# A change to a kernel

A Trainium2 kernel in raw Bass. Each change is traced through the code before it is run; then its result is given, and at the end why.

## The inputs

From the reference program:

~~~python
D_MODEL = 1024
BATCH = 1
SEQ = 256
DEPTH = 2
DEC_BATCH = 8
DEC_SEQ = 8
PAST_LEN = 2048
PAGE_SIZE = 128
HEAD_DIM = 64
N_HEADS = 8
N_KV_HEADS = 2
GROUP = N_HEADS // N_KV_HEADS
ATTN_DIM = N_HEADS * HEAD_DIM
KV_DIM = N_KV_HEADS * HEAD_DIM
WINDOW = 128
ATTN_SCALE = HEAD_DIM ** -0.5
CONV_DIM = 256
CONV_WIDTH = 3
N_MEM = 256
MEM_HEADS = 4
MEM_DIM = MEM_HEADS * HEAD_DIM
N_BRANCH = 3
IN_DIM = ATTN_DIM + 2 * KV_DIM + 3 * CONV_DIM + MEM_DIM + N_BRANCH * D_MODEL
D_FF = 2816
N_EXPERTS = 8
TOP_K = 2
N_DENSE = (DEPTH + 1) // 2
N_MOE = DEPTH // 2
ALPHA = (2 * DEPTH) ** 0.25
BETA = (8 * DEPTH) ** -0.25
LN_EPS = 1e-5
kernel_name = "hybrid_swa_sink_shortconv_memxattn_moe_deepnorm_step"
~~~

The reference program's inputs, by name, type and shape:

~~~text
x_prompt: float32 [1, 256, 1024]
x_sample: float32 [8, 8, 1024]
mem_prompt: float32 [1, 256, 1024]
cache_win_k: float32 [2, 8, 128, 2, 64]
cache_win_v: float32 [2, 8, 128, 2, 64]
cache_conv: float32 [2, 8, 2, 256]
cache_mem_k: float32 [2, 8, 256, 4, 64]
cache_mem_v: float32 [2, 8, 256, 4, 64]
w_in: float32 [2, 1024, 4864]
conv_w: float32 [2, 3, 256]
sink: float32 [2, 8]
p_attn: float32 [2, 512, 1024]
p_conv: float32 [2, 256, 1024]
p_mem: float32 [2, 256, 1024]
w_o: float32 [2, 1024, 1024]
w_mem_k: float32 [2, 1024, 256]
w_mem_v: float32 [2, 1024, 256]
ln1_g: float32 [2, 1024]
ln1_b: float32 [2, 1024]
ln2_g: float32 [2, 1024]
ln2_b: float32 [2, 1024]
ffn_w_gate: float32 [1, 1024, 2816]
ffn_w_up: float32 [1, 1024, 2816]
ffn_w_down: float32 [1, 2816, 1024]
router_w: float32 [1, 1024, 8]
router_b: float32 [1, 8]
exp_w_gate: float32 [1, 8, 1024, 2816]
exp_w_up: float32 [1, 8, 1024, 2816]
exp_w_down: float32 [1, 8, 2816, 1024]
~~~

## The kernel

This version passes the check below. Parts that the changes do not touch are left out, as marked.

~~~python
from contextlib import ExitStack
import concourse.bass as bass
from concourse import mybir
F32 = mybir.dt.float32
F32R = mybir.dt.float32r
BF16 = mybir.dt.bfloat16
I32 = mybir.dt.int32
U32 = mybir.dt.uint32
ALU = mybir.AluOpType
ACT = mybir.ActivationFunctionType
AX = mybir.AxisListType.X
P = 128
D = 1024
KD = D // P
NP = 256
NB = 8
TS = 8
NS = NB * TS
T = NP + NS
HD = 64
NEG = -1.0e30
SCALE = HD ** -0.5
ALPHA = 4 ** 0.25
EPS = 1e-5
FF = 2816
NBLK = FF // 256
KF = FF // P
DOWN_K = ((0, 8), (8, 16), (16, KF))
# ... lines 29 to 40 left out
TILES = ((0, 128), (128, 128), (256, 64))
# ... lines 42 to 59 left out
        at, width = HIDDEN[h]
# ... lines 61 to 111 left out
    after = {0: [], 1: [("event", "memk", 0, 0)], 3: []}
# ... lines 113 to 124 left out
        after[w].sort(key=lambda x: 3 if x[0] == "event" and x[1] != "probs" else order[x[0]])
# ... lines 126 to 153 left out
def build_trunk(nc, A, O):
    with ExitStack() as ctx:
# ... lines 156 to 171 left out
        def sem(name):
            return ctx.enter_context(nc.semaphore(name))
# ... lines 174 to 180 left out
        ident = take("ident", [P, P])
        mean_of_at = place["at"]
        mean_of = take("mean_of", [P, P])
# ... lines 184 to 189 left out
        small = take("small", [P, 64])
        eps = take("eps", [P, 1])
        rb = take("rb", [NE, 1])
        std_at = place["at"]
        std = take("std", [P, T])
# ... lines 195 to 211 left out
        qT = take("qT", [P, 4, NP])
        qS = take("qS", [P, NB, 4, TS])
        qmT = take("qmT", [P, 2, NP])
        qm_diag = take("qm_diag", [P, 2, NB, 32])
        kvT = take("kvT", [P, 2, T])
        uext = take("uext", [P, 2, NP + 2 + NB * (TS + 2)])
# ... lines 218 to 236 left out
        xstage = at("xstage", [P, 3, D], F32, mix_at)
        mstage = at("mstage", [P, 2, D], F32, mix_at + 12288)
        mTh = at("mTh", [P, KD, NP], F32R, oah_at)
        mTl = at("mTl", [P, KD, NP], F32R, oah_at + 8192)
        mtok = at("mtok", [P, 2, 2, 256], F32, mix_at + 36864)
        vstage = at("vstage", [76, P], F32, mix_at + 40960)
        hTh = at("hTh", [P, 22, T], F32R, mix_at)
        hTl = at("hTl", [P, 22, T], F32R, mix_at + 4 * 22 * T)
        silu = at("silu", [P, 2, 2, T], F32, mix_at + 8 * 22 * T)
        hfull = at("hfull", [P, 2, 2, T], F32, mix_at + 8 * 22 * T + 16 * T)
# ... lines 247 to 256 stand in the diff
        xtokl = take("xtokl", [P, 2, D], F32R)
        xsam = take("xsam", [P, D], F32R)
        xel = take("xel", [P, KD, 2 * P], F32R)
        acc = take("acc", [P, 3, D])
        heh = take("heh", [P, 14, P], F32R)
# ... lines 262 to 264 left out
        ygh = take("ygh", [P, 2, D], F32R)
        ygl = take("ygl", [P, 2, D], F32R)
# ... lines 267 to 271 left out
        pair = take("pair", [P, 3, 4])
# ... lines 273 to 294 left out
        yraw = [nc.alloc_sbuf_tensor_at(f"yraw{j}", [P, D], F32, offset=ygh_at + 4 * D * j) for j in range(2)]
        place_tmp, place_row, share = top[:, :, 0:2], top[:, :, 2:4], top[:, :, 4:6]
        place_idx, token_idx, rank_e, limit = topi[:, :, 0:2], topi[:, :, 2:4], chosen, cnt[:, 0:1]
        row_at = [rows_at + 4 * D * i for i in range(5)] + [rows_at]
        rows = [nc.alloc_sbuf_tensor_at(f"rows{i}", [P, D], F32, offset=o) for i, o in enumerate(row_at)]
        slots_in = [nc.alloc_sbuf_tensor_at(f"slots_in{j}", [P, D], F32, offset=rows_at + 4 * D * j) for j in range(2)]
        ybuf = nc.dram_tensor("ybuf", (ROUNDS * NE * P, D), F32).ap()
# ... lines 302 to 304 left out
        yout = at("yout", [P, 3, D], F32, scratch_at)
        junk = at("junk", [P, 3, D], F32, scratch_at + 4 * 3 * D)
# ... lines 307 to 311 left out
        zeros = at("zeros", [P, UNIT], F32, mem_kT_at)
        gain = at("gain", [P, D], F32, ring_at + 4 * UNIT)
        shift = at("shift", [P, D], F32, ring_at + 4 * UNIT + 4 * D)
        low_moe = low + [at(f"low{s}", [P, UNIT], F32R, ext_at + 4 * UNIT * (s - RING))
                         for s in range(RING, RING_MOE)]
# ... lines 317 to 324 stand in the diff
        lo_done = sem("lo_done")
        unit_done = sem("unit_done")
        zeroed = sem("zeroed")
        ld_x = [sem(f"ld_x{t}") for t in range(3)]
# ... lines 329 to 369 left out
        first_cp = sem("first_cp")
        shifted = sem("shifted")
        centered_late = sem("centered_late")
        x_full = sem("x_full")
        ahead = sem("ahead")
        summed = sem("summed")
        sq_summed = sem("sq_summed")
        mean_mm = sem("mean_mm")
        mean_cp = sem("mean_cp")
# ... lines 379 to 385 stand in the diff
        rstd_done = sem("rstd_done")
        normed = sem("normed")
        xh_done = sem("xh_done")
        x_new = sem("x_new")
# ... lines 390 to 399 left out
        rt_diff = sem("rt_diff")
        rt_exp = sem("rt_exp")
# ... lines 402 to 448 left out
        START = [(bank, k % 3, 4 * (k // 3)) for k, bank in enumerate((2, 3, 4, 5, 6, 7))]
        START += [(bank, k // 2, 4 * (k % 2)) for k, bank in enumerate((4, 5, 6, 7))]
# ... lines 451 to 483 left out
        def unit_source(u):
# ... lines 485 to 502 left out
            k0, k1 = DOWN_K[i % 3]
# ... lines 504 to 507 left out
        def _(sp):
# ... lines 509 to 533 left out
            def expert_unit(e, m):
                unit = EXPERT[m % NX]
                s = (m + MOE_FIRST) % RING_MOE
                if unit[0] == "d":
                    i = unit[1]
                    src = A["exp_w_down"][0][expert(e), 256 * i:256 * i + 256, :]
                    sp.dma_start(tiled(raw_moe[s], D), src.rearrange("o (k p) n -> p (o k) n", p=P)).then_inc(ld[s], 16)
# ... lines 541 to 583 left out
            for buf, name in ((gain, "ln2_g"), (shift, "ln2_b")):
                sp.dma_start(buf[:, :], A[name][1:2, :].to_broadcast([P, D])).then_inc(ld_gb, 16)
            for t, (t0, tn) in enumerate(TILES):
                sp.wait_ge(fin_cp, t + 1)
                dst = (O["y_prompt"][0, t0:t0 + tn, :] if t < 2
# ... lines 589 to 592 left out
        def _(pool):
            steps = [0]
            def link(ins):
                steps[0] += 1
                ins.then_inc(pchain, 1)
                pool.wait_ge(pchain, steps[0])
            link(pool.memset(ident[:, :], 0.0))
            pool.affine_select(out=ident[:, :], in_=ident[:, :], compare_op=ALU.not_equal, fill=1.0,
                               base=0, pattern=[[-1, P]], channel_multiplier=1).then_inc(const, 1)
            pool.memset(mean_of[:, :], 1.0 / D).then_inc(const, 1)
# ... lines 603 to 607 left out
            pool.memset(eps[:, :], EPS).then_inc(const, 1)
# ... lines 609 to 612 left out
            for i, name in enumerate(("ln1_g", "ln1_b", "ln2_g", "ln2_b")):
# ... lines 614 to 627 left out
            for l in range(2):
                pool.dma_start(sink_p[:, l, :], A["sink"][l:l + 1, :].to_broadcast([P, 8])).then_inc(ld_const, 16)
                for kv in range(2):
                    for b in range(4):
                        pool.dma_start(
                            sink_s[32 * b:32 * b + 32, l, kv:kv + 1],
                            A["sink"][l, 4 * kv:4 * kv + 4].unsqueeze(1).to_broadcast([4, 8]).unsqueeze(2)
                        ).then_inc(ld_const, 16)
            for i, (buf, name) in enumerate(((mtok, "mem_k_prompt"), (mv, "mem_v_prompt"))):
# ... lines 637 to 641 left out
            def sums(L):
                st = stats[L % 2]
                for f in range(1, KD - 2):
                    if f == 1:
                        pool.wait_ge(shifted, 2 * L + 2)
                    else:
                        pool.wait_ge(resid, KD * L + f + 1)
                        pool.wait_ge(summed, 5 * L + f - 1)
                        pool.wait_ge(sq_summed, 5 * L + f - 1)
                    pool.tensor_tensor(st[:, S1, :], x[:, 0, :] if f == 1 else st[:, S1, :], x[:, f, :], ALU.add
                                       ).then_inc(summed, 1)
                    pool.wait_ge(squared, KD * L + f + 1)
                    pool.tensor_tensor(st[:, S2, :], st[:, SQ if f == 1 else S2, :], st[:, SQ + f % 2, :], ALU.add
# ... lines 655 to 661 stand in the diff
                if l == 1:
                    sums(1)
                    centre(1)
                    pool.wait_ge(unit_done, UNIT_OF[("fd", 0, NDOWN - 1)] + 1)
                    pool.memset(qm_diag[:, :, :, :], 0.0).then_inc(zeroed, 1)
# ... lines 667 to 682 left out
                for i, kind in enumerate("kv"):
# ... lines 684 to 720 left out
            link(pool.tensor_tensor(rb[:, :], rb[:, :], rb[:, :], ALU.subtract))
# ... lines 722 to 730 left out
            link(pool.tensor_tensor(rb[:, :], rb[:, :], rb[:, :], ALU.subtract))
            pool.wait_ge(xe_lo, loops * 4 + 12)
            link(pool.tensor_tensor(rb[:, :], rb[:, :], rb[:, :], ALU.subtract))
# ... lines 734 to 744 left out
        def _(act):
            def hi(n):
# ... lines 747 to 752 left out
                act.activation(high[n % HI_RING][:, columns(n)], raw[n % RING][:, columns(n)], ACT.Copy).then_inc(hi_done, 1)
            def hi_moe(step, m):
# ... lines 755 to 757 left out
                act.activation(high[(N_DENSE + m) % HI_RING][:, :], raw_moe[s][:, :], ACT.Copy).then_inc(hi_done, 1)
            def start_part(k):
                act.wait_ge(start_tr, k + 1)
                bank, t, f = START[k]
                t0, tn = TILES[t]
                src = ps[:, bank, :].rearrange("p (f t) -> p f t", t=P)[:, :, 0:tn]
                act.activation((xh if k < X_STARTS else mTh)[:, f:f + 4, t0:t0 + tn], src, ACT.Copy).then_inc(start_hi, 1)
            for h, done in ((0, first_hi), (1, hi_done)):
# ... lines 766 to 768 left out
                act.activation(high[0][:, HALVES[h]], raw[0][:, HALVES[h]], ACT.Copy).then_inc(done, 1)
            hi(1)
            act.wait_ge(const, CONSTS)
            def memory():
                for k in range(X_STARTS, len(START)):
                    start_part(k)
                for n, u in enumerate(MEM_UNITS):
                    hi(UNIT_OF[u] + AHEAD)
                    if n in (1, 2):
                        l = n - 1
                        act.wait_ge(mkT_tr, l + 1)
                        act.activation(mkT[:, l, :, :], ps[:, 4 + l, :].rearrange("p (a m) -> p a m", m=256),
                                       ACT.Copy).then_inc(mkT_cp, 1)
            def event_copy(l, e):
                kind, g, r = e
                act.wait_ge(tr_mm, l * N_EVENTS + EVENT_NO[e] + 1)
                if kind == "memk":
                    act.activation(mem_kT[:, 2 * r:2 * r + 2, :, :],
                                   ps_tr[:, :, :].rearrange("p b (a m) -> p b a m", m=256), ACT.Copy).then_inc(tr_cp, 1)
                elif kind == "kvtok":
# ... lines 789 to 792 left out
                    act.activation(uext[:, :, NP + 2:].rearrange("p f (b t) -> p f b t", t=TS + 2)[:, :, :, 0:2],
                                   ps_tr[:, 0, 384:416].rearrange("p (f b r) -> p f b r", f=2, r=2),
                                   ACT.Copy).then_inc(tr_cp, 1)
                elif kind == "conv":
                    act.activation(uout[:, :], ps_tr[0:18, 0, 0:256], ACT.Copy).then_inc(tr_cp, 1)
                elif kind == "wink":
                    act.activation(win_kT[:, :, :], ps_tr[:, :, :].rearrange("p b (s m) -> p (b s) m", m=P),
                                   ACT.Copy).then_inc(tr_cp, 1)
                else:
# ... lines 802 to 804 left out
                    if jk == "smem":
                        act.activation(pT[:, :, 0:128], ps_tr[:, :, 0:128], ACT.Copy).then_inc(tr_cp, 1)
                    elif jk == "pmem" or (jk == "pwin" and ji[0] == 1):
                        act.activation(pT[:, :, :], ps_tr[:, :, :], ACT.Copy).then_inc(tr_cp, 1)
                    elif jk == "pwin":
                        act.activation(pT[:, 0, :], ps_tr[:, 0, :], ACT.Copy).then_inc(tr_cp, 1)
                    else:
                        act.activation(pT[:, 0, :], ps_tr[:, 0, :], ACT.Copy)
                        act.activation(pT[0:64, 1, :], ps_tr[0:64, 1, :], ACT.Copy).then_inc(tr_cp, 1)
            def exps(l, j):
# ... lines 815 to 823 left out
                for g in range(n):
                    src, scale = (sc, 1.0) if win else (ps_sc, SCALE)
                    last = act.activation(sc[:, g, 0:w], src[:, g, 0:w], ACT.Exp, bias=small[:, 8 + g:9 + g],
                                          scale=scale, accum_out=small[:, 16 + g:17 + g])
                if win:
                    last = act.activation(small[:, 24:28], small[:, 12:16], ACT.Exp)
                last.then_inc(exp_done, 1)
            def by_token(l, j):
                act.wait_ge(pvt_mm, 2 * l + JOBS[j][1] + 1)
                act.activation(otok[:, :], ps[:, 3, 0:256], ACT.Copy).then_inc(pvt_cp, 1)
            def o_copy(l, j):
                act.wait_ge(pv_mm, l * NJ + j + 1)
                for high_part, _, view, src in attention_out(j):
                    last = act.activation(view(high_part), src, ACT.Copy)
                last.then_inc(o_hi, 1)
            def z_copy(l, f):
# ... lines 840 to 842 left out
                if 2 <= f < 6:
                    for a in range(2):
                        head = 2 * (f - 2) + a
                        kv, g = head // 4, head % 4
                        to, of = slice(64 * kv, 64 * kv + 64), slice(64 * a, 64 * a + 64)
                        act.activation(qT[to, g, :], src[of, 0:NP], ACT.Copy)
                        last = act.activation(qS[to, :, g, :], src[of, NP:T].rearrange("p (b t) -> p b t", t=TS), ACT.Copy)
                elif 6 <= f < 8:
                    last = act.activation(kvT[:, f - 6, :], src, ACT.Copy)
                elif 8 <= f < 14:
                    last = act.activation(hbc[:, f - 8, :], src, ACT.Copy)
                elif f < 2:
                    p = f
                    act.wait_ge(zeroed, 2 * l + 2)
                    act.activation(qmT[:, p, :], src[:, 0:NP], ACT.Copy)
                    for a in range(2):
                        h = slice(64 * a, 64 * a + 64)
                        last = act.activation(qm_diag[h, p, :, (2 * p + a) * 8:(2 * p + a) * 8 + 8],
                                              src[h, NP:T].rearrange("p (b t) -> p b t", t=8), ACT.Copy)
                else:
                    g = (f - 14) % 8
                    if f >= 22:
                        act.wait_ge(merge_done, l * len(MERGES)
                                    + MERGE_NO[("pconv" if f < 30 else "pmem", g)] + 1)
                    last = act.activation(gate[:, g, :], src, ACT.Tanh, scale=0.5)
                last.then_inc(z_cp, 1)
            def first_mean(L):
                act.wait_ge(first_mm, L + 1)
                act.activation(stats[L % 2][:, SHIFT, :], ps[:, MEAN, 0:T], ACT.Copy, scale=4.0).then_inc(first_cp, 1)
            def square(L, f):
                if f < 2:
                    act.wait_ge(shifted, 2 * L + f + 1)
                else:
                    act.wait_ge(resid, KD * L + f + 1)
                    act.wait_ge(sq_summed, 5 * L + max(f - 2, 1))
                act.activation(stats[L % 2][:, SQ + f % 2, :], x[:, f, :], ACT.Square).then_inc(squared, 1)
            def layer_norm(L, split, vec):
                sq = sq_dense
                if L in (0, 2):
                    act.wait_ge(dma_mid, 16 * (8 + 20 * (L // 2 + 1)))
# ... lines 883 to 892 stand in the diff
                for f in range(KD):
                    act.wait_ge(normed, KD * L + f + 1)
                    g, b = vecs[:, vec + f:vec + f + 1], vecs[:, vec + 16 + f:vec + 17 + f]
                    out, done = (x, x_done) if not split else (xh, xh_done) if f < 2 else (x, x_full)
                    act.activation(out[:, f, :], sq[:, f, :], ACT.Identity, scale=g, bias=b).then_inc(done, 1)
                    if split and f >= 3:
                        rounded(f - 1)
                if split:
                    rounded(KD - 1)
            def mixer(l):
                units = layer_units(l)
                for i, u in enumerate(units):
                    n = UNIT_OF[u]
                    hi(n + AHEAD)
                    if u[0] == "z":
                        z_copy(l, 2 * u[2])
                        z_copy(l, 2 * u[2] + 1)
                        if u[2] == 7:
                            act.wait_ge(conv_done, l + 1)
                            act.activation(och[:, :, :], hbc[:, 4:6, :], ACT.Copy).then_inc(och_done, 1)
# ... lines 913 to 923 left out
                    if u[0] == "pattn":
                        for f in range(4 * u[2], 4 * u[2] + 4):
                            act.wait_ge(merge_done, l * len(MERGES) + MERGE_NO[("pattn", f)] + 1)
                            act.activation(xh[:, f, :], merged[:, f, :], ACT.Copy, scale=0.5).then_inc(mh_done, 1)
                    if u[0] == "wo" and u[2] >= 1:
# ... lines 929 to 933 left out
            layer_norm(0, True, 0)
            for i in range(NBLK):
                for half in range(2):
                    hi(UNIT_OF[("fg" if half == 0 else "fu", 0, i)] + AHEAD)
                    if half == 0 and i >= 1:
                        act.wait_ge(ff_h, i)
                        act.activation(hTh[:, 2 * i - 2:2 * i, :], hfull[:, (i - 1) % 2, :, :], ACT.Copy).then_inc(ff_hi, 1)
# ... lines 941 to 946 left out
            act.activation(hTh[:, 2 * NBLK - 2:2 * NBLK, :], hfull[:, (NBLK - 1) % 2, :, :], ACT.Copy).then_inc(ff_hi, 1)
# ... lines 948 to 955 left out
            layer_norm(1, True, 32)
            mixer(1)
            layer_norm(2, False, 8)
            def xtok_hi(k):
                t, half = k % 3, slice(512 * (k // 3), 512 * (k // 3) + 512)
                act.wait_ge(xt_mm, k + 1)
                if t < 2:
                    act.activation(xtokh[:, t, half], ps[:, XT_BANK[k], :], ACT.Copy).then_inc(xt_hi, 1)
                else:
                    act.activation(xsam[:, half], ps[:, XT_BANK[k], :], ACT.Copy).then_inc(xt_hi, 1)
            def gathered(first, c, bank=7, scale=1.0 / ALPHA):
                act.wait_ge(gath_mm, first + (c + 1))
                act.activation(xeh[:, 2 * c:2 * c + 2, :], ps[:, bank, :].rearrange("p (f s) -> p f s", s=2 * P),
                               ACT.Copy, scale=scale).then_inc(xe_hi, 1)
            def hidden_hi(at, h):
                tiles = HIDDEN[h][1] // P
                act.wait_ge(e_tr, at + (h + 1))
                act.activation(heh[:, HID_TILE[h]:HID_TILE[h] + tiles, :],
                               ps[:, 6, 0:P * tiles].rearrange("p (f s) -> p f s", s=P), ACT.Copy).then_inc(e_hi, 1)
            act.wait_ge(rt_mm, 1)
            act.wait_ge(ld_const, CONST_LOADS + 32)
# ... lines 977 to 982 stand in the diff
                act.activation(acc[:, k % 3, half], ps[:, XT_BANK[k], :], ACT.Copy, scale=ALPHA).then_inc(acc_cp, 1)
            for k in range(3):
                residual(k)
            gathered(0, 0, FIRST_BANK[0], 1.0)
            for k in range(3, 6):
# ... lines 988 to 995 stand in the diff
                for m in range(NPAIR):
                    j, n = divmod(m, NX)
                    if not final or m + AHEAD < NPAIR:
                        hi_moe(step, m + AHEAD)
# ... lines 1000 to 1007 left out
                    if n == NX - 1 and not final:
                        act.wait_ge(unit_done, step * NPAIR + (N_DENSE + m + 1))
                        if not first:
                            act.wait_ge(y_stored, before * 32 + 16 * (j + 1))
                        act.activation(yraw[j][:, :], ps[:, 0:2, :].rearrange("p b n -> p (b n)"), ACT.Copy).then_inc(y_out, 1)
                    if n == NX - 1 and final:
# ... lines 1014 to 1016 left out
                        act.activation(ygh[:, j, :], ps[:, 0:2, :].rearrange("p b n -> p (b n)"), ACT.Copy,
                                       scale=gs[:, j:j + 1]).then_inc(y_hi, 1)
            pair_of_experts(0, first=True)
# ... lines 1020 to 1025 left out
            act.activation(row_f[:, 2:3], eps[:, 0:1], ACT.Sqrt)
            def total_of(t):
                act.wait_ge(acc_done, 2 * t + 2)
                act.activation(yout[:, t, :], acc[:, t, :], ACT.Copy, accum_out=stat[:, t, 0:1]).then_inc(sum_done, 1)
            def deviation(t):
                act.wait_ge(mean_done, t + 1)
                act.activation(junk[:, t, :], acc[:, t, :], ACT.Square, bias=stat[:, t, 1:2],
                               accum_out=stat[:, t, 2:3]).then_inc(sq_sum, 1)
                act.wait_ge(sq_sum, t + 1)
                act.activation(stat[:, t, 3:4], stat[:, t, 2:3], ACT.Sqrt, scale=1.0 / D, bias=eps[:, 0:1]).then_inc(sdev_done, 1)
# ... lines 1036 to 1042 left out
        def _(dve):
            links = [0]
            def link(ins):
                links[0] += 1
                ins.then_inc(chain, 1)
                dve.wait_ge(chain, links[0])
            def lo_moe(step, m):
                s = (m + MOE_FIRST) % RING_MOE
                dve.wait_ge(hi_done, step * NPAIR + (N_DENSE + m + 1))
                dve.tensor_tensor(low_moe[s][:, :], raw_moe[s][:, :],
                                  high[(N_DENSE + m) % HI_RING][:, :].bitcast(F32), ALU.subtract).then_inc(lo_done, 1)
            def lo(n):
# ... lines 1055 to 1059 left out
                dve.tensor_tensor(low[n % RING][:, cols], raw[n % RING][:, cols],
                                  high[n % HI_RING][:, cols].bitcast(F32), ALU.subtract).then_inc(lo_done, 1)
            def start_part(k):
                bank, t, f = START[k]
                t0, tn = TILES[t]
                src = ps[:, bank, :].rearrange("p (f t) -> p f t", t=P)[:, :, 0:tn]
                high_part, low_part = (xh, xl) if k < X_STARTS else (mTh, mTl)
                dve.wait_ge(start_hi, k + 1)
                dve.tensor_tensor(low_part[:, f:f + 4, t0:t0 + tn], src,
                                  high_part[:, f:f + 4, t0:t0 + tn].bitcast(F32), ALU.subtract).then_inc(start_lo, 1)
            for h, (before_it, done) in enumerate(((first_hi, first_lo), (hi_done, lo_done))):
# ... lines 1071 to 1073 left out
                dve.tensor_tensor(low[0][:, HALVES[h]], raw[0][:, HALVES[h]],
                                  high[0][:, HALVES[h]].bitcast(F32), ALU.subtract).then_inc(done, 1)
            lo(1)
            def masks():
# ... lines 1078 to 1082 left out
                for bg in range(2):
                    first, last_key = row_f[:, 2:3], row_f[:, 3:4]
# ... lines 1085 to 1105 left out
            def scores(l, j):
# ... lines 1107 to 1109 left out
                if kind in ("smem", "pmem"):
# ... lines 1111 to 1113 left out
                    dve.tensor_scalar(small[:, 8:8 + n], small[:, 0:n], -SCALE, None, ALU.mult).then_inc(sc_cp, 1)
# ... lines 1115 to 1131 left out
                link(dve.tensor_reduce(small[:, 0:n], sc[:, 0:n, 0:w], AX, ALU.max))
                link(dve.tensor_scalar(small[:, 4:4 + n], small[:, 0:n], -1.0, None, ALU.mult))
                v = lambda c: small[:, c:c + 4].rearrange("p (a b) -> p a b", b=2)
                link(dve.tensor_tensor(v(8), v(4), nsink, ALU.min))
                dve.tensor_tensor(v(12), v(8), nsink, ALU.subtract).then_inc(sc_cp, 1)
            def normalise(l, j):
# ... lines 1138 to 1140 left out
                den = small[:, 16:16 + n]
                if kind in ("pwin", "swin"):
                    link(dve.tensor_tensor(den, den, small[:, 24:28], ALU.add))
                link(dve.reciprocal(small[:, 20:20 + n], den))
                dve.tensor_tensor(sc[:, 0:n, 0:w], sc[:, 0:n, 0:w],
                                  small[:, 20:20 + n].unsqueeze(2).to_broadcast([P, n, w]), ALU.mult).then_inc(probs, 1)
            def o_low(l, j):
                dve.wait_ge(o_hi, l * NJ + j + 1)
                for bh, bl, view, src in attention_out(j):
                    last = dve.tensor_tensor(view(bl), src, view(bh).bitcast(F32), ALU.subtract)
                last.then_inc(o_lo, 1)
            def conv(l):
# ... lines 1153 to 1156 left out
                smp = lambda s: uext[:, :, NP + 2:].rearrange("p f (b t) -> p f b t", t=TS + 2)[:, :, :, s:s + TS]
                bt = lambda a: a[:, :, NP:T].rearrange("p f (b t) -> p f b t", t=TS)
                link(dve.tensor_tensor(uext[:, :, 2:NP + 2], c_gate[:, :, 0:NP], h[:, :, 0:NP], ALU.mult))
                for f in range(2):
                    link(dve.tensor_tensor(smp(2)[:, f], bt(c_gate)[:, f], bt(h)[:, f], ALU.mult))
                for f in range(2):
                    w = lambda j: vecs[:, 64 + 6 * l + 2 * j + f:65 + 6 * l + 2 * j + f]
                    for out, u in ((c_gate[:, f, 0:NP], lambda s: uext[:, f, s:s + NP]),
# ... lines 1165 to 1169 left out
            def last_rows(l):
                dve.tensor_copy(ulast[:, :, 0:2], uext[:, :, NP:NP + 2])
                dve.tensor_copy(ulast[:, :, 2:18].rearrange("p f (b r) -> p f b r", r=2),
                                uext[:, :, NP + 2:].rearrange("p f (b t) -> p f b t", t=TS + 2)[:, :, :, TS:TS + 2]
# ... lines 1174 to 1183 left out
            def merged_lo(l, f):
                dve.wait_ge(mh_done, KD * l + f + 1)
                dve.scalar_tensor_tensor(xl[:, f, :], merged[:, f, :], 0.5, xh[:, f, :].bitcast(F32),
                                         ALU.mult, ALU.subtract).then_inc(ml_done, 1)
            def shift_first(L):
                dve.wait_ge(first_cp, L + 1)
                for f in range(2):
                    dve.tensor_tensor(x[:, f, :], x[:, f, :], stats[L % 2][:, SHIFT, :], ALU.subtract).then_inc(shifted, 1)
            def centre_late(L, f):
                if f == KD - 1:
                    dve.wait_ge(squared, KD * L + KD)
                dve.tensor_tensor(x[:, f, :], x[:, f, :], stats[L % 2][:, MU, :], ALU.subtract).then_inc(centered_late, 1)
            def shift_ahead(L, f):
                dve.scalar_tensor_tensor(x[:, f, :], x[:, f, :], ALPHA, stats[L % 2][:, SHIFT, :], ALU.mult, ALU.subtract
# ... lines 1198 to 1201 left out
                else:
                    dve.wait_ge(ahead, 6 * L + f - 1)
                    dve.tensor_tensor(x[:, f, :], x[:, f, :], out, ALU.add).then_inc(resid, 1)
            def residual(l, f):
                n = l * len(OUTS) + OUT_NO[("wo", f)]
# ... lines 1207 to 1233 stand in the diff
                    dve.wait_ge(xh_done, KD * L + f + 1)
# ... lines 1235 to 1242 stand in the diff
                        low_part(f - 1)
                    if f >= 4:
                        low_part(f - 2)
                    if f < 2:
                        dve.wait_ge(normed, KD * L + f + 1)
                        dve.tensor_scalar(x[:, f, :], sq[:, f, :], vecs[:, vec + f:vec + f + 1],
                                          vecs[:, vec + 16 + f:vec + 17 + f], ALU.mult, ALU.add).then_inc(x_new, 1)
                if vec is not None:
                    low_part(KD - 2)
                    low_part(KD - 1)
            def mixer(l):
                pending = None
                for i, u in enumerate(layer_units(l)):
# ... lines 1256 to 1275 left out
                    if u == ("z", l, 8):
                        dve.wait_ge(och_done, l + 1)
                        dve.tensor_tensor(ocl[:, :, :], hbc[:, 4:6, :], och[:, :, :].bitcast(F32), ALU.subtract).then_inc(ocl_done, 1)
# ... lines 1279 to 1290 left out
                    if u[0] == "wo":
# ... lines 1292 to 1305 left out
            layer_norm(0, 0)
            def ffn_low(i):
                dve.wait_ge(ff_hi, i + 1)
                dve.tensor_tensor(hTl[:, 2 * i:2 * i + 2, :], hfull[:, i % 2, :, :],
                                  hTh[:, 2 * i:2 * i + 2, :].bitcast(F32), ALU.subtract).then_inc(ff_lo, 1)
# ... lines 1311 to 1341 left out
            def xtok_lo(k):
                t, half = k % 3, slice(512 * (k // 3), 512 * (k // 3) + 512)
                dve.wait_ge(xt_hi, k + 1)
                if t < 2:
                    dve.tensor_tensor(xtokl[:, t, half], ps[:, XT_BANK[k], :], xtokh[:, t, half].bitcast(F32),
                                      ALU.subtract).then_inc(xt_lo, 1)
                else:
                    dve.tensor_tensor(xsam[64:128, half], ps[64:128, XT_BANK[k], :], xsam[64:128, half].bitcast(F32),
                                      ALU.subtract).then_inc(xt_lo, 1)
# ... lines 1351 to 1356 left out
            dve.tensor_tensor(pair[:, :, 0:1], top[:, :, 1:2], top[:, :, 0:1], ALU.subtract).then_inc(rt_diff, 1)
# ... lines 1358 to 1380 left out
            def gate_columns(step):
# ... lines 1382 to 1385 left out
                dve.tensor_tensor(gsplit[:, :, :, 1], gcur[:, :, :], gsplit[:, :, :, 0].bitcast(F32),
                                  ALU.subtract).then_inc(gc_done, 1)
            def tokens_lo(first, c, bank=7, scale=1.0 / ALPHA):
                dve.wait_ge(xe_hi, first + (c + 1))
                dve.scalar_tensor_tensor(xel[:, 2 * c:2 * c + 2, :], ps[:, bank, :].rearrange("p (f s) -> p f s", s=2 * P), scale,
                                         xeh[:, 2 * c:2 * c + 2, :].bitcast(F32), ALU.mult, ALU.subtract).then_inc(xe_lo, 1)
# ... lines 1392 to 1404 left out
            dve.wait_ge(rt_exp, 1)
# ... lines 1406 to 1440 left out
            def hidden_lo(at, h):
# ... lines 1442 to 1444 left out
                dve.tensor_tensor(hel[:, to, :], ps[:, 6, 0:P * tiles].rearrange("p (f s) -> p f s", s=P),
                                  heh[:, to, :].bitcast(F32), ALU.subtract).then_inc(e_lo, 1)
            dve.wait_ge(acc_cp, 6)
            def pair_of_experts(step, before=0, first=False, final=False, next_final=False):
                for m in range(NPAIR):
# ... lines 1450 to 1477 left out
                    if n == NX - 1 and final:
                        dve.wait_ge(y_hi, j + 1)
                        dve.scalar_tensor_tensor(ygl[:, j, :], ps[:, 0:2, :].rearrange("p b n -> p (b n)"), gs[:, j:j + 1],
                                                 ygh[:, j, :].bitcast(F32), ALU.mult, ALU.subtract).then_inc(y_lo, 1)
# ... lines 1482 to 1492 left out
            def minus_mean(t):
                dve.wait_ge(sum_done, t + 1)
                dve.tensor_scalar(stat[:, t, 1:2], stat[:, t, 0:1], -1.0 / D, None, ALU.mult).then_inc(mean_done, 1)
# ... lines 1496 to 1520 left out
        def _(pe):
# ... lines 1522 to 1528 left out
            def start_part(k):
                bank, t, f0 = START[k]
# ... lines 1531 to 1540 left out
            def memory():
# ... lines 1542 to 1545 left out
                for n, u in enumerate(MEM_UNITS):
# ... lines 1547 to 1566 left out
                    if n == 2:
                        pe.wait_ge(ld_vec, 5 * 16)
                        pe.transpose(ps[:, 7, 0:76], vstage[:, :], ident[0:76, 0:76]).then_inc(start_tr, 1)
# ... lines 1570 to 1615 left out
            def scores(l, j):
# ... lines 1617 to 1627 left out
                elif kind == "pmem":
                    pe.wait_ge(mkT_cp, 2)
                    for s in (0, 2, 1, 3):
                        h = SEGMENT_HEADS[s]
                        r = slice(64 * (h % 2), 64 * (h % 2) + 64)
                        last = pe.matmul(ps_sc[:, s, :], qmT[r, h // 2, 128 * idx:128 * idx + 128],
                                         mkT[r, l, h // 2, :], start=True, stop=True)
                elif kind == "pwin":
                    n, gp = idx
                    for g in range(2):
                        for kv in range(2):
                            r = slice(64 * kv, 64 * kv + 64)
                            last = pe.matmul(ps_sc[:, 2 * kv + g, 0:128 * (n + 1)], qT[r, 2 * gp + g, 128 * n:128 * n + 128],
                                             kvT[r, 0, 0:128 * (n + 1)], start=True, stop=True)
                else:
                    pe.wait_ge(tr_cp, l * N_EVENTS + EVENT_NO[("wink", 0, 0)] + 1)
                    for kv in range(2):
                        r = slice(64 * kv, 64 * kv + 64)
                        for bg in range(2):
                            for b in range(4):
# ... lines 1648 to 1651 left out
                                last = pe.matmul(out[:, 128:192], q, kvT[r, 0, NP:T], start=True, stop=True)
                last.then_inc(sc_mm, 1)
            def values(l, j):
# ... lines 1655 to 1666 left out
                elif kind == "pmem":
                    pe.wait_ge(mem_cp, 3 + l)
                    for first in (0, 1):
                        for t in range(2):
                            for s in (first, first + 2):
# ... lines 1672 to 1690 left out
            def turn_values(l, j):
                pe.wait_ge(pvt_cp, 2 * l + JOBS[j][1] + 1)
                for p in range(2):
                    last = pe.transpose(ps[:, 3, 256 + 128 * p:256 + 128 * p + 128], otok[:, 128 * p:128 * p + 128], ident[:, :])
                last.then_inc(pv_mm, 1)
            def free_bank(l, q):
# ... lines 1697 to 1701 left out
                elif kind == "wo":
                    pe.wait_ge(resid, 16 * l + f + 1)
                else:
                    pe.wait_ge(merge_done, l * len(MERGES) + MERGE_NO[(kind, f)] + 1)
            def mean_tile(bank, tile, first, last):
                return pe.matmul(ps[:, bank, 0:T], mean_of[:, :], tile, start=first, stop=last)
            def first_mean(L):
                pe.wait_ge(resid, KD * L + 2)
# ... lines 1710 to 1741 stand in the diff
                    if n == 0:
                        pe.wait_ge(first_lo, 1)
                        wh, wl = high[0], low[0]
                    else:
                        wh, wl = weights(n)
                    if u[0] in ("z", "wo"):
# ... lines 1748 to 1753 left out
                    else:
                        tiles, kn, width = [(u[0], f) for f in range(KD)], 2, D
# ... lines 1756 to 1760 left out
                    side_by_side = i == 0 or u == ("wo", l, 0)
                    if side_by_side:
                        qs = [OUT_NO[tile] for tile in tiles]
                        for k in range(KD):
# ... lines 1765 to 1772 left out
                            for m in range(2):
                                if k == 0:
                                    free_bank(l, qs[m])
                                c = slice(256 * k + 128 * m, 256 * k + 128 * m + 128)
                                last = product(ps[:, (l * len(OUTS) + qs[m]) % 3, 0:T], wh[:, c], wl[:, c],
                                               xh[:, k, :], xl[:, k, :], k == 0, k == KD - 1)
                                if m == 0 and k == KD - 1:
                                    last.then_inc(out_mm, 1)
                    for m, tile in enumerate(() if side_by_side else tiles):
# ... lines 1782 to 1787 stand in the diff
                        if m < len(tiles) - 1:
                            last.then_inc(out_mm, 1)
                        if m == 0 and u == ("wo", l, 1):
                            first_mean(2 * l)
                    last.then_inc(unit_done, 1)
# ... lines 1793 to 1805 left out
            layer_norm(0)
            for i in range(NBLK):
                for half, kind in enumerate(("fg", "fu")):
# ... lines 1809 to 1815 left out
                    for m, k in order:
                        if i == 0 and half == 0 and m == 0:
                            pe.wait_ge(xl_done, k + 1)
                        c = slice(256 * k + 128 * m, 256 * k + 128 * m + 128)
# ... lines 1820 to 1822 left out
            for i in range(NDOWN):
                n = UNIT_OF[("fd", 0, i)]
                wh, wl = weights(n)
                p, (k0, k1) = i // 3, DOWN_K[i % 3]
                pe.wait_ge(ff_lo, k1 // 2)
# ... lines 1828 to 1833 stand in the diff
                                       k == 0, k == KF - 1)
                    if f % 2 == 0 and k1 == KF:
                        last.then_inc(down_mm, 1)
                    if i == 3 and f % 2 == 0:
                        first_mean(1)
                last.then_inc(unit_done, 1)
            layer_norm(1)
            mixer(1)
            layer_norm(2)
# ... lines 1843 to 1847 left out
            def turn(bank, cols, columns, tn, eye):
                last = pe.transpose(ps[0:tn, bank, cols], columns, eye)
                if tn < P:
                    last = pe.matmul(ps[tn:P, bank, cols], columns, eye, start=True, stop=True)
                return last
            def token_major(k):
                t0, tn = TILES[k % 3]
                for f in range(4):
                    last = turn(XT_BANK[k], slice(P * f, P * f + P), x[:, 4 * (k // 3) + f, t0:t0 + tn], tn, ident[:, :])
# ... lines 1857 to 1859 left out
            for t, (t0, tn) in enumerate(TILES):
                last = turn(1, slice(NE * t, NE * t + NE), logitT[:, t0:t0 + tn], tn, ident[0:NE, 0:NE])
# ... lines 1862 to 1866 left out
            for t, (t0, tn) in enumerate(TILES):
# ... lines 1868 to 1871 left out
            for t, (t0, tn) in enumerate(TILES):
# ... lines 1873 to 1876 left out
            def gather(c, bank):
                for f in range(2):
                    cols = slice(P * (2 * c + f), P * (2 * c + f) + P)
                    out = ps[:, bank, 2 * P * f:2 * P * f + 2 * P]
# ... lines 1881 to 1886 left out
            def turn_slots(c, bank):
                for f in range(2):
                    for j in range(2):
                        last = pe.transpose(ps[:, bank, 2 * P * f + P * j:2 * P * f + P * j + P],
                                            slots_in[j][:, P * (2 * c + f):P * (2 * c + f) + P], ident[:, :])
                last.then_inc(gath_mm, 1)
            def slots_of(j):
                pe.wait_ge(oh_done, 2)
                for t, (t0, tn) in enumerate(TILES):
                    last = pe.transpose(ps[:, SLOT_BANK[j], t0:t0 + tn], onehot[0:tn, t, j, :].bitcast(F32), ident[0:tn, 0:tn])
                last.then_inc(slot_mm, 1)
            def gates_of():
                for j in range(2):
                    for t, (t0, tn) in enumerate(TILES):
# ... lines 1901 to 1903 left out
            def scatter(out, g, j, first, last):
                half = slice(512 * (g % 2), 512 * (g % 2) + 512)
                tokens = slot[:, j, P * (g // 2):P * (g // 2) + P]
                pe.matmul(out, tokens, ygh[:, j, half], start=first, stop=False)
# ... lines 1908 to 2025 left out
~~~

## The check

Each version is built for the chip and then run in the instruction-level simulator with its race detector on. The run must end, and the outputs must be finite and agree with the reference within bounds. A version can fail by a data race, a semaphore race, a deadlock, NaN or inf, wrong values, a read of memory that it has not written, or a refusal by the build. The simulator fills memory that was never written with NaN and refuses most reads of bytes that still belong to an earlier tile.

## Change 1, to the kernel above

~~~diff
--- before.py
+++ after.py
@@ -247,10 +247,11 @@
         stats_at = (mix_at + 4 * KD * T, mix_at + 8 * 22 * T)
         stats = [at(f"stats{i}", [P, 6, T], F32, stats_at[i]) for i in range(2)]
         S1, S2, SQ, SHIFT, MU = 0, 1, 2, 4, 5
-        POOL_TILES = 4
-        KEEP_BUSY = 2
-        moments = small[:, 32:48].rearrange("p (c t) -> p c t", t=4)
-        TOKEN_MEAN, MEAN_SQ, DEV, RSTD = (moments[:, c, 0:3] for c in range(4))
+        POOL_TILES = (1, 2, 3, 4)
+        OWN_TILES = (0, 5, 6, 7)
+        KEEP_BUSY = 3
+        FOLD = T // 4
+        fold_mean, fold_sq, fold_dev, fold_rstd = (std[:, FOLD * i:FOLD * i + FOLD] for i in range(4))
         place["at"] = scratch_at
         rows_at = place["at"]
         xtokh = take("xtokh", [P, 2, D], F32R)
@@ -317,8 +318,7 @@
         ps = ctx.enter_context(nc.psum_tensor("ps", [P, 8, 512], F32))
         ps_sc = ps[:, 4:6, :].rearrange("p b (s w) -> p (b s) w", w=256)
         ps_tr = ps[:, 6:8, :]
-        MEAN, RSTD_BANK, BUSY, TOK_SQ, TOK_MEAN = 4, 5, 3, 6, 7
-        TOKENS = (0, 128, T - 128)
+        MEAN, RSTD_BANK, BUSY, FOLD_SQ, FOLD_MEAN = 4, 5, 3, 6, 7
         DOWN_BANK = (4, 5, 6, 7, 0, 1, 2, 3)
         ld = [sem(f"loaded{s}") for s in range(RING_MOE)]
         hi_done = sem("hi_done")
@@ -379,7 +379,7 @@
         var_done = sem("var_done")
         centered = sem("centered")
         squared = sem("squared")
-        tok_mm = sem("tok_mm")
+        fold_mm = sem("fold_mm")
         var_mm = sem("var_mm")
         rstd_mm = sem("rstd_mm")
         std_done = sem("std_done")
@@ -655,7 +655,7 @@
                                        ).then_inc(sq_summed, 1)
             def centre(L):
                 pool.wait_ge(mean_cp, L + 1)
-                for f in range(POOL_TILES):
+                for f in POOL_TILES:
                     pool.tensor_tensor(x[:, f, :], x[:, f, :], stats[L % 2][:, MU, :], ALU.subtract).then_inc(centered, 1)
             for l in range(2):
                 e0, j0 = l * N_EVENTS, l * NJ
@@ -883,10 +883,10 @@
                 act.activation(row_f[:, 2:3], eps[:, 0:1], ACT.Sqrt)
                 square(L, KD - 2)
                 square(L, KD - 1)
+                act.wait_ge(var_done, L + 1)
+                act.activation(fold_dev, fold_dev, ACT.Sqrt, bias=eps[:, 0:1]).then_inc(std_done, 1)
                 act.wait_ge(mean_mm, L + 1)
                 act.activation(stats[L % 2][:, MU, :], ps[:, MEAN, 0:T], ACT.Copy).then_inc(mean_cp, 1)
-                act.wait_ge(var_done, L + 1)
-                act.activation(DEV, DEV, ACT.Sqrt, bias=eps[:, 0:1]).then_inc(std_done, 1)
                 def rounded(f):
                     act.wait_ge(x_full, (KD - 2) * L + f - 1)
                     act.activation(xh[:, f, :], x[:, f, :], ACT.Copy).then_inc(xh_done, 1)
@@ -977,6 +977,8 @@
             act.activation(logitT[:, :], ps[0:NE, 0, 0:T], ACT.Identity, bias=rb[:, 0:1]).then_inc(rt_bias, 1)
             for k in range(6):
                 xtok_hi(k)
+            act.wait_ge(rt_diff, 1)
+            act.activation(pair[:, :, 1:2], pair[:, :, 0:1], ACT.Exp).then_inc(rt_exp, 1)
             def residual(k):
                 half = slice(512 * (k // 3), 512 * (k // 3) + 512)
                 act.wait_ge(xt_lo, k + 1)
@@ -988,8 +990,6 @@
                 residual(k)
             for c in range(1, 4):
                 gathered(0, c, FIRST_BANK[c], 1.0)
-            act.wait_ge(rt_diff, 1)
-            act.activation(pair[:, :, 1:2], pair[:, :, 0:1], ACT.Exp).then_inc(rt_exp, 1)
             act.activation(row_f[:, 2:3], eps[:, 0:1], ACT.Copy).then_inc(e_silu, 1)
             def pair_of_experts(step, before=0, first=False, final=False):
                 act.activation(row_f[:, 3:4], eps[:, 0:1], ACT.Silu)
@@ -1207,27 +1207,24 @@
                 wait_out(dve, l, ("wo", f))
                 add_out(2 * l, f, ps[:, n % 3, 0:T])
             def layer_norm(L, vec):
-                by_tile = lambda bank: ps[:, bank, 0:6].rearrange("p (t c) -> p t c", c=2)[:, :, 0]
-                dve.wait_ge(tok_mm, L + 1)
-                link(dve.tensor_copy(TOKEN_MEAN, by_tile(TOK_MEAN)))
-                link(dve.tensor_tensor(MEAN_SQ, TOKEN_MEAN, TOKEN_MEAN, ALU.mult))
+                dve.wait_ge(fold_mm, L + 1)
+                link(dve.tensor_copy(fold_mean, ps[:, FOLD_MEAN, 0:FOLD]))
+                link(dve.tensor_tensor(fold_sq, fold_mean, fold_mean, ALU.mult))
                 dve.wait_ge(var_mm, L + 1)
-                dve.tensor_tensor(DEV, by_tile(TOK_SQ), MEAN_SQ, ALU.subtract).then_inc(var_done, 1)
+                dve.tensor_tensor(fold_dev, ps[:, FOLD_SQ, 0:FOLD], fold_sq, ALU.subtract).then_inc(var_done, 1)
+                dve.wait_ge(std_done, L + 1)
+                dve.reciprocal(fold_rstd, fold_dev).then_inc(rstd_done, 1)
                 dve.wait_ge(mean_cp, L + 1)
-                centre_late(L, POOL_TILES)
-                dve.wait_ge(std_done, L + 1)
-                link(dve.reciprocal(RSTD, DEV))
-                dve.scalar_tensor_tensor(std[:, 0:NP].rearrange("p (t c) -> p t c", c=P),
-                                         ident[:, :].unsqueeze(1).to_broadcast([P, 2, P]), float(D),
-                                         RSTD[:, 0:2].unsqueeze(2).to_broadcast([P, 2, P]), ALU.mult, ALU.mult)
-                dve.tensor_scalar(std[:, NP:T], ident[:, P - NS:P], RSTD[:, 2:3], float(D), ALU.mult, ALU.mult
-                                  ).then_inc(rstd_done, 1)
-                centre_late(L, POOL_TILES + 1)
+                centre_late(L, OWN_TILES[0])
                 dve.wait_ge(rstd_mm, L + 1)
                 sq = sq_dense
                 def normal(f):
-                    dve.wait_ge(centered if f < POOL_TILES else centered_late, POOL_TILES * L + f % POOL_TILES + 1)
-                    dve.tensor_tensor(sq[:, f, :], x[:, f, :], ps[:, RSTD_BANK, 0:T], ALU.mult).then_inc(normed, 1)
+                    if f in POOL_TILES:
+                        dve.wait_ge(centered, len(POOL_TILES) * L + POOL_TILES.index(f) + 1)
+                    else:
+                        dve.wait_ge(centered_late, len(OWN_TILES) * L + OWN_TILES.index(f) + 1)
+                    dve.scalar_tensor_tensor(sq[:, f, :], x[:, f, :], float(D), ps[:, RSTD_BANK, 0:T], ALU.mult, ALU.mult
+                                             ).then_inc(normed, 1)
                 def low_part(f):
                     if f < 2:
                         dve.wait_ge(x_new, 2 * L + f + 1)
@@ -1235,8 +1232,8 @@
                     dve.tensor_tensor(xl[:, f, :], x[:, f, :], xh[:, f, :].bitcast(F32), ALU.subtract).then_inc(xl_done, 1)
                 for f in range(KD):
                     normal(f)
-                    if 2 <= f < KD - POOL_TILES:
-                        centre_late(L, POOL_TILES + f)
+                    if 2 <= f < 2 + len(OWN_TILES) - 1:
+                        centre_late(L, OWN_TILES[f - 1])
                     if vec is None:
                         continue
                     if f in (1, 2):
@@ -1710,32 +1707,38 @@
                 for f in range(2):
                     last = mean_tile(MEAN, x[:, f, :], f == 0, f == 1)
                 last.then_inc(first_mm, 1)
-            def token_tile(bank, tile, first, last):
-                for t, t0 in enumerate(TOKENS):
-                    done = pe.matmul(ps[:, bank, 2 * t:2 * t + 2], tile[:, t0:t0 + P], mean_of[:, 0:2],
-                                     start=first and t == 0, stop=last and t == 2)
+            def fold_tile(bank, tile, first, last):
+                for g in range(4):
+                    done = pe.matmul(ps[32 * g:32 * g + 32, bank, 0:FOLD], mean_of[:, 0:32], tile[:, FOLD * g:FOLD * g + FOLD],
+                                     start=first, stop=last)
                 return done
-            def layer_norm(L):
+            def first_sums(L):
                 st = stats[L % 2]
                 pe.wait_ge(summed, 5 * L + 5)
                 mean_tile(MEAN, st[:, S1, :], True, False)
-                token_tile(TOK_MEAN, st[:, S1, :], True, False)
+                fold_tile(FOLD_MEAN, st[:, S1, :], True, False)
+                pe.wait_ge(sq_summed, 5 * L + 5)
+                fold_tile(FOLD_SQ, st[:, S2, :], True, False)
+            def layer_norm(L):
+                st = stats[L % 2]
                 pe.wait_ge(resid, KD * L + KD - 1)
                 mean_tile(MEAN, x[:, KD - 2, :], False, False)
-                token_tile(TOK_MEAN, x[:, KD - 2, :], False, False)
-                pe.wait_ge(sq_summed, 5 * L + 5)
-                token_tile(TOK_SQ, st[:, S2, :], True, False)
+                fold_tile(FOLD_MEAN, x[:, KD - 2, :], False, False)
                 pe.wait_ge(squared, KD * L + KD - 1)
-                token_tile(TOK_SQ, st[:, SQ + KD % 2, :], False, False)
+                fold_tile(FOLD_SQ, st[:, SQ + KD % 2, :], False, False)
                 pe.wait_ge(resid, KD * L + KD)
-                token_tile(TOK_MEAN, x[:, KD - 1, :], False, True).then_inc(tok_mm, 1)
+                fold_tile(FOLD_MEAN, x[:, KD - 1, :], False, True).then_inc(fold_mm, 1)
+                pe.wait_ge(squared, KD * L + KD)
+                fold_tile(FOLD_SQ, st[:, SQ + (KD - 1) % 2, :], False, True).then_inc(var_mm, 1)
                 mean_tile(MEAN, x[:, KD - 1, :], False, True).then_inc(mean_mm, 1)
-                pe.wait_ge(squared, KD * L + KD)
-                token_tile(TOK_SQ, st[:, SQ + (KD - 1) % 2, :], False, True).then_inc(var_mm, 1)
                 for k in range(KEEP_BUSY):
                     mean_tile(BUSY, st[:, S1, :], True, True)
                 pe.wait_ge(rstd_done, L + 1)
-                mean_tile(RSTD_BANK, std[:, :], True, True).then_inc(rstd_mm, 1)
+                for g in range(4):
+                    r = slice(32 * g, 32 * g + 1)
+                    last = pe.matmul(ps[:, RSTD_BANK, FOLD * g:FOLD * g + FOLD], mean_of[r, :], fold_rstd[r, :],
+                                     start=True, stop=True)
+                last.then_inc(rstd_mm, 1)
             def mixer(l):
                 for i, u in enumerate(layer_units(l)):
                     n = UNIT_OF[u]
@@ -1782,6 +1785,8 @@
                         q = OUT_NO[tile]
                         free_bank(l, q)
                         for k in range(kn):
+                            if u == ("wo", l, 3) and m == 1 and k == KD - 3:
+                                first_sums(2 * l)
                             c = slice(width * k + 128 * m, width * k + 128 * m + 128)
                             last = product(ps[:, (l * len(OUTS) + q) % 3, 0:T], wh[:, c], wl[:, c],
                                            ah[:, k, :], al[:, k, :], k == 0, k == kn - 1)
@@ -1828,6 +1833,8 @@
                 if i % 3 == 0 and p in (0, 2):
                     pe.wait_ge(ff_h, NBLK - 1 if p == 0 else NBLK)
                 for f in (2 * p, 2 * p + 1):
+                    if f == KD - 1 and k1 == KF:
+                        first_sums(1)
                     for k in range(k0, k1):
                         c = slice(256 * (k - k0) + 128 * (f % 2), 256 * (k - k0) + 128 * (f % 2) + 128)
                         last = product(ps[:, DOWN_BANK[f], 0:T], wh[:, c], wl[:, c], hTh[:, k, :], hTl[:, k, :],
~~~

### Trace

1. The diff, hunk by hunk.
- Constants: `POOL_TILES` becomes (1,2,3,4), `OWN_TILES` (0,5,6,7), `KEEP_BUSY` 3, `FOLD` = 320 // 4 = 80; `fold_mean`, `fold_sq`, `fold_dev`, `fold_rstd` are columns 0:80, 80:160, 160:240, 240:320 of `std`.
- Banks 6 and 7 are renamed `FOLD_SQ`, `FOLD_MEAN`.
- `tok_mm` is renamed `fold_mm`.
- Pool `centre` runs over tiles 1 to 4; `centered`.
- ScalarE `layer_norm`: Sqrt on `fold_dev` now stands before the copy of bank 4 to `MU`.
- ScalarE router Exp on `pair` moves ahead of `residual`, `gathered`; `rt_diff`, `rt_exp`.
- VectorE `layer_norm`: folded statistics, reciprocal, `centre_late(L, 0)`, `normal` with factor `D`.
- VectorE loop: `centre_late` of 5, 6, 7 after f = 2, 3, 4.
- TensorE: `fold_tile`, `first_sums`, reordered `layer_norm`, four K=1 matmuls into bank 5.
- `first_sums(2*l)` inside unit ("wo", l, 3); `first_sums(1)` inside the last down unit.

2. `fold_tile`. For g = 0 to 3 the output is `ps[32*g:32*g+32, bank, 0:80]`, the stationary operand `mean_of[:, 0:32]` is [128, 32] and the moving operand [128, 80], tokens 0:80 up to 240:320. Output starts 0, 32, 64, 96 are column tile positions. Do four `start=True` matmuls in one bank clear each other's bits? The Trainium skill, PSUM — Partial Sum Buffer, states that the cleared region is the bank times the quadrants written, that groups in different quadrants are independent and that different column tiles may share a bank. Each g owns one quadrant, so the three accumulations per group (S1, x6, x7) add up properly.

3. Values. `fold_mean` holds the mean of token 80g+j on partitions 32g to 32g+31, `fold_dev` = mean of squares minus `fold_sq`, then Sqrt with `eps`, then reciprocal. The last matmuls multiply `mean_of[r, :]` (1/D, shape [1,128]) with `fold_rstd[r, :]` ([1,80]): rstd/D on 128 partitions at columns 80g. `normal` multiplies by `float(D)`, with one PSUM input. All four quarters of `std` are written before they are read: copy, `link`, mult, `link`, subtract, `var_done`, `std_done`, `rstd_done`. The arithmetic agrees with the old form.

4. Centring counts. `centered` rises 4 per layer norm, `centered_late` 4. For L = 0: f=0 waits `centered_late` 1, raised by `centre_late(0, 0)`; f=1 to 4 wait `centered` 1 to 4; after f=2, 3, 4 come tiles `OWN_TILES[1..3]` = 5, 6, 7; f=5, 6, 7 wait 2, 3, 4. For L = 2, f=7 waits 12. Every increment on the same queue precedes its wait. Is x0 overwritten while TensorE or Pool still read it? The write follows `mean_cp`, which follows `mean_mm`, now the last matmul reading x7 and behind `first_sums`, which waited for `summed` 5L+5 and `sq_summed` 5L+5. Those waits cover the readers.

5. A cycle in the new order? `var_mm` needs `squared` 8L+8; ScalarE issues both squares before `act.wait_ge(var_done, L+1)`. VectorE: `fold_mm`, `var_mm`, `var_done`; ScalarE: `std_done`, then `mean_mm`, which TensorE raises straight after `var_mm` with no wait between. TensorE then waits `rstd_done`, raised by VectorE before its wait on `mean_cp`. The chain is linear.

6. Banks during layer norm. VectorE reads bank 7 after `fold_mm` while TensorE writes banks 6 and 4; it reads bank 6 after `var_mm` while TensorE writes 4 and 3; ScalarE reads bank 4 after `mean_mm` while TensorE writes 3 and 5. No two engines meet in a bank. The third `KEEP_BUSY` matmul repeats a write to bank 3 from the same full tile.

7. `first_sums(0)` and `(2)`. Unit ("wo", l, 3), m = 1 is output tile 7, in banks 0 to 2. `summed` 5 needs `resid` 8L+6, tile 5, which comes from unit 2, already issued. Bank 4 was read by `first_mean` on ScalarE: `first_cp`, `shifted`, `summed` order that. Which of the mixer's readers of banks 6 and 7 come last is left out.

8. `first_sums(1)`. NDOWN = 12; i = 11 gives p = 3, k1 = 22, f = 6 then 7, so it fires once, before f = 7, while banks 2 and 3 hold the down sums. It writes banks 4, 7, 6, which held tiles 0, 3, 2. `summed` 10 stands behind Pool's `pool.wait_ge(resid, 14)`, so VectorE has read all three. `down_mm` for f = 4 and `unit_done` for i = 8 were raised earlier, so the wait can be met.

9. The router Exp. `rt_diff` is raised at line 1357, after `xtok_lo` is defined. Does VectorE need `acc_cp` or `xe_hi` before it? The printed waits on those stand later (`tokens_lo`, `dve.wait_ge(acc_cp, 6)`). Lines 1351 to 1356 and TensorE's 1857 to 1859 and 1862 to 1866 are left out; no printed line closes a cycle.

10. The four matmuls into `RSTD_BANK`. g=0: `r = slice(0, 1)`, output `ps[:, 5, 0:80]`; g=1: `slice(32, 33)`, `ps[:, 5, 80:160]`; g=2: `slice(64, 65)`, 160:240; g=3: `slice(96, 97)`, 240:320. The operand starts 0, 32, 64, 96 are legal and set the row tile position, so these are four row tiles. All four write bank 5 on all 128 partitions. The `start=True` flags clear bits only, and nothing accumulates, so the data of earlier g survive. What orders the four writes? The loop holds no wait; only `last.then_inc(rstd_mm, 1)` follows it. The Trainium skill, TensorE: Matmul & The Clock Gate, states that matmuls in distinct row groups run concurrently, about 4 ns apart, although they start and end in program order. The Trainium skill, PSUM — Partial Sum Buffer, states that different row tiles cannot use one bank at the same time, that software must synchronise them, and that disjoint columns do not help; an error was measured from 4 fp32 columns, and here there are 80. By contrast the passing `scores` sends its two row halves to banks 4 and 5 (`2 * kv + g`, order (0, 2, 1, 3)). The old line was one K=128 matmul. This conflict is new and arises at L = 0, 1 and 2.

11. Weighing. Steps 2 to 9 close on printed lines, apart from the unprinted neighbours in steps 7 and 9. Step 10 does not close: four row tiles write bank 5 back to back with no semaphore, on every schedule, first in `layer_norm(0)`, well before the router. The operands follow the tile position rule, so the build should accept them. The forecast is a data race, reported as a PSUM bank conflict between the matmuls for g = 0 and g = 1.

Verdict before the run: it fails with a data race (chance of passing: 24 in 100).

### Result

The version failed with a data race.

~~~text
PsumBankConflict: PSUM bank conflict (core 0): PE WRITE(ps) and the earlier PE WRITE(ps) both use PSUM bank 5, partitions 0-31, and nothing orders them: the earlier instruction is PE instruction #1801 and engine PE is only synchronized with PE instructions through #1796. PSUM collision: two Tensor Engine matmuls from different row tiles (stationary operands at SBUF partitions 0 and 32, tiling mode 32x128) write the same PSUM bank quadrant (partitions 0-127 and 0-127) without ordering. The PE array runs different row tiles of one tiling mode concurrently; on trn2 this is NRT error 1004 (PSUM_COLLISION) at 4 or more fp32 columns per matmul and silently wrong sums at 1-2 columns.
Prior Instruction I-9674 :  PE Matmult wait:S[rstd_done]>=1 out=[dt.float32@ps_set+2560:[[4096, 128], [1, 80]]] in=[dt.float32@std_75_set+240:[[320, 1], [1, 80]], dt.float32@mean_of_66_set:[[128, 1], [1, 128]]] start_tensor_calc=True stop_tensor_calc=True tile_size=(32, 128) tile_position=(0, 0) 
Current Instruction I-9675 :  PE Matmult out=[dt.float32@ps_set+2640:[[4096, 128], [1, 80]]] in=[dt.float32@std_75_set+10480:[[320, 1], [1, 80]], dt.float32@mean_of_66_set+4096:[[128, 1], [1, 128]]] start_tensor_calc=True stop_tensor_calc=True tile_size=(32, 128) tile_position=(32, 0) 
~~~

## Trying a fix

Step 10 of the trace found this fault: I-9674 and I-9675 are its g = 0 and g = 1, stationary operands at partitions 0 and 32, offsets 2560 and 2640 being columns 0 and 80 of bank 5. The repair makes each row tile wait for its predecessor's completion.

~~~diff
--- before.py
+++ after.py
@@ -1217,5 +1217,5 @@
                 dve.wait_ge(mean_cp, L + 1)
                 centre_late(L, OWN_TILES[0])
-                dve.wait_ge(rstd_mm, L + 1)
+                dve.wait_ge(rstd_mm, 4 * L + 4)
                 sq = sq_dense
                 def normal(f):
@@ -1737,7 +1737,7 @@
                 for g in range(4):
                     r = slice(32 * g, 32 * g + 1)
-                    last = pe.matmul(ps[:, RSTD_BANK, FOLD * g:FOLD * g + FOLD], mean_of[r, :], fold_rstd[r, :],
-                                     start=True, stop=True)
-                last.then_inc(rstd_mm, 1)
+                    pe.matmul(ps[:, RSTD_BANK, FOLD * g:FOLD * g + FOLD], mean_of[r, :], fold_rstd[r, :],
+                              start=True, stop=True).then_inc(rstd_mm, 1)
+                    pe.wait_ge(rstd_mm, 4 * L + g + 1)
             def mixer(l):
                 for i, u in enumerate(layer_units(l)):
~~~

Each matmul now raises `rstd_mm` on completion and TensorE waits for that count before the next row tile, so no two overlap in bank 5. VectorE waits for 4, 8 and 12, hence for all four column ranges. No wait depends on a later increment. The risks are a left-out waiter on `rstd_mm` with the old count, and a second fault behind this one: the readers of banks 6 and 7, or the moved router Exp. These look less likely than a pass. Chance of passing: 77 in 100.

The patched version passed the check.

The run confirms that ordering the four row tiles closes the conflict in bank 5 and that no second fault showed behind it; the patched version was not run on a chip. The patch cures the fault and keeps the whole change. It gives up the overlap of the four matmuls. The wait after g = 3 is more order than this fault needs, and no run tested it alone.

## Why change 1 failed

The rule comes from the message and from the PSUM page cited in step 10: different row tiles of one tiling mode must not write one bank and quadrant at once, and program order alone does not separate them. Before the change one K=128 `mean_tile` filled the bank from a single row tile, so there was no second tile to meet.

A chip would be harmed: with 80 fp32 columns, the page and the message give error 1004 (not run).

The trace in hindsight. Step 10 decided the case and holds: it read the row tiles off `r` and found no wait in the loop. Step 11 named the pair g = 0 and g = 1 in `layer_norm(0)`, as reported.

The first run settles that the build accepts the K=1 operands and the column-tile outputs of step 2. Step 7 (last readers of banks 6 and 7) and step 9 (router Exp) rested on left-out lines, and step 8 took NDOWN = 12 without its definition. The patched version keeps the `first_sums` calls and the moved Exp unaltered and passes, which closes these points for the simulator only.

To carry over. When one matmul is replaced by several whose operands start at different partitions (0, 32, 64, 96), list the bank and output partitions of each. Different row tiles of one tiling mode writing the same bank and quadrant need separate banks, or a wait or an explicit drain between them, even with disjoint columns.
